# A change to a kernel

A Trainium2 kernel in Tile for eight cores. Each change is traced through the code before it is run; then its result is given, and at the end why.

## The inputs

From the reference program:

~~~python
D_MODEL = 1024
BATCH = 1
SEQ = 2048
DEPTH = 1
N_MIXERS = 4
D_FF = 4 * D_MODEL
RMS_EPS = 1e-6
CONV_KERNEL = 31
SHORT_CONV = 3
FOX_HEADS = 16
FOX_HEAD_DIM = D_MODEL // FOX_HEADS
Q_BLOCK = 128
GLA_HEADS = 4
GLA_DK = D_MODEL // 2
GLA_DV = D_MODEL
GLA_DK_HEAD = GLA_DK // GLA_HEADS
GLA_DV_HEAD = GLA_DV // GLA_HEADS
GLA_GATE_RANK = 16
GLA_TAU = 16.0
GLA_CHUNK = 64
kernel_name = "interleaved_conv_fox_gla_hybrid"
_drawn_inputs = setup_float32
def setup_float32(seed: int = 0) -> dict:
    key = jax.random.key(0)
    ks = iter(jax.random.split(key, 40))
    f32 = jnp.float32
    def nrm(shape, scale):
        return jax.random.normal(next(ks), shape, f32) * scale
    def gain(shape):
        return 1.0 + nrm(shape, 0.05)
    nA, nB, nC, nD = (_layers_of(m) for m in range(N_MIXERS))
    D = D_MODEL
    return {
        "x": nrm((BATCH, SEQ, D), 1.0),
        "mix_norm": gain((DEPTH, D)),
        "mlp_norm": gain((DEPTH, D)),
        "mlp_w1": nrm((DEPTH, D, D_FF), D ** -0.5),
        "mlp_w2": nrm((DEPTH, D_FF, D), D_FF ** -0.5),
        "a_w_in": nrm((nA, D, 2 * D), D ** -0.5),
        "a_b_in": nrm((nA, 2 * D), 0.02),
        "a_conv_w": nrm((nA, CONV_KERNEL, D), CONV_KERNEL ** -0.5),
        "a_conv_b": nrm((nA, D), 0.02),
        "a_ln_g": gain((nA, D)),
        "a_ln_b": nrm((nA, D), 0.02),
        "a_w_out": nrm((nA, D, D), D ** -0.5),
        "a_b_out": nrm((nA, D), 0.02),
        "b_w_in": nrm((nB, D, 3 * D), D ** -0.5),
        "b_conv_w": nrm((nB, SHORT_CONV, D), SHORT_CONV ** -0.5),
        "b_w_out": nrm((nB, D, D), D ** -0.5),
        "c_w_qkv": nrm((nC, D, 3 * D), D ** -0.5),
        "c_q_norm": gain((nC, FOX_HEAD_DIM)),
        "c_k_norm": gain((nC, FOX_HEAD_DIM)),
        "c_w_f": nrm((nC, D, FOX_HEADS), 0.1 * D ** -0.5),
        "c_b_f": 2.0 + nrm((nC, FOX_HEADS), 1.0),
        "c_w_out": nrm((nC, D, D), D ** -0.5),
        "d_w_in": nrm((nD, D, 2 * GLA_DK + 2 * GLA_DV), D ** -0.5),
        "d_w_g1": nrm((nD, D, GLA_GATE_RANK), D ** -0.5),
        "d_w_g2": nrm((nD, GLA_GATE_RANK, GLA_DK), GLA_GATE_RANK ** -0.5),
        "d_b_g": nrm((nD, GLA_DK), 0.02),
        "d_o_norm": gain((nD, GLA_DV_HEAD)),
        "d_w_out": nrm((nD, GLA_DV, D), GLA_DV ** -0.5),
    }
def setup_float32(seed=0):
    import zlib
    import numpy as np
    out = dict(_drawn_inputs(seed))
    spreads = {}
    factors = {'a_b_in': 4.834, 'a_conv_b': 2.802, 'a_ln_b': 5.095, 'a_b_out': 3.09}
    for name, (base, spread) in spreads.items():
        noise = np.random.default_rng([zlib.crc32(name.encode()), seed]).standard_normal(out[name].shape)
        drawn = base * np.exp(spread * noise) if base else spread * noise
        out[name] = __import__('jax').numpy.asarray(drawn.astype(out[name].dtype))
    for name, factor in factors.items():
        out[name] = (out[name] * factor).astype(out[name].dtype)
    return out
def setup_inputs():
    return {k: jnp.asarray(v).astype(jnp.bfloat16) for k, v in setup_float32(0).items()}
~~~

## The kernel

This version passes the check below.

~~~python
import concourse.bass as bass
import concourse.tile as tile
from concourse import mybir
from concourse.masks import make_identity
from concourse.replica_groups import get_cc_xor_peer_info
BF = mybir.dt.bfloat16
F32 = mybir.dt.float32
ACT = mybir.ActivationFunctionType
ALU = mybir.AluOpType
AX = mybir.AxisListType
T = 256
H = 32
N2 = 128 - H
D = 1024
KT = 8
FF = 4096
FT = 32
RW = 136
HW = 288
EPS = 1e-6
NA1 = 12
NA2 = 18
def input_shard_spec():
    return {"x": (None, ("core_a", "core_b", "hbm"), None)}
def kernel(tc, ins, outs):
    nc = tc.nc
    out = outs[0]
    ET = mybir.EngineType
    consts = tc.alloc_tile_pool(name="consts", bufs=1)
    ps = tc.alloc_tile_pool(name="ps", bufs=1, space=bass.MemoryType.PSUM)
    wres = tc.alloc_tile_pool(name="wres", bufs=1)
    early = tc.alloc_tile_pool(name="early", bufs=1)
    x_d = ins["x"][0]
    w_out_d = ins["a_w_out"][0]
    w1_d = ins["mlp_w1"][0]
    w2_d = ins["mlp_w2"][0]
    def big(shape, dt, name):
        return ps.tile(shape, dt, name=name, tag="big", bufs=5)
    x_t = [consts.tile([128, D], BF, name=f"x_t{h}") for h in range(2)]
    xh_t = early.tile([128, D], BF, name="xh_t")
    cw = early.tile([32, D], BF, name="cw")
    wz = early.tile([128, 512], BF, name="wz")
    ident = consts.tile([128, 128], BF, name="ident")
    nhalf = consts.tile([128, 2], F32, name="nhalf")
    warm = consts.tile([128, 1], F32, name="warm")
    w_in = [consts.tile([128, KT, D], BF, name=f"w_in{s}", tag=f"w_in{s}") for s in range(2)]
    wv = [ins["a_w_in"][0][:, s * D:(s + 1) * D].rearrange("(k p) c -> p k c", p=128) for s in range(2)]
    def load_win(eng, s, q, k0=0, k1=KT):
        eng.dma_start(w_in[s][:, k0:k1, q * 256:(q + 1) * 256], wv[s][:, k0:k1, q * 256:(q + 1) * 256])
    region = tc.manual_schedule(engines={ET.PE, ET.DVE, ET.Activation, ET.Pool, ET.SP})
    region.__enter__()
    nc.vector.memset(nhalf[:], -0.5)
    nc.scalar.activation(warm[:], nhalf[:, 0:1], ACT.Sigmoid)
    nc.vector.memset(cw[0:1, :], 0.0)
    nc.vector.memset(xh_t[32:64, :], 0.0)
    nc.vector.memset(xh_t[64:128, :], 0.0)
    nc.gpsimd.memset(wz[:], 1.0)
    make_identity(nc, ident[:])
    vrow_a = early.tile([24, 128], BF, name="vrow_a")
    vrow_b = early.tile([32, 128], BF, name="vrow_b")
    bo = early.tile([128, D], BF, name="bo")
    def load_row(eng, dst, src, lo, n):
        eng.dma_start(dst[lo:lo + n, :], ins[src][0].rearrange("(r c) -> r c", c=128))
    nc.sync.dma_start(x_t[0][:], x_d[128:256, :])
    nc.sync.dma_start(xh_t[0:H, :], x_d[128 - H:128, :])
    nc.sync.dma_start(cw[1:32, :], ins["a_conv_w"][0])
    load_win(nc.sync, 1, 0, 0, 4)
    load_row(nc.sync, vrow_a, "mix_norm", 0, 8)
    load_row(nc.sync, vrow_a, "a_b_in", 8, 16)
    load_win(nc.sync, 1, 0, 4, 8)
    load_win(nc.sync, 0, 0)
    load_win(nc.sync, 1, 1)
    load_win(nc.sync, 0, 1)
    for src, lo in (("a_conv_b", 0), ("a_ln_g", 8), ("a_ln_b", 16), ("mlp_norm", 24)):
        load_row(nc.sync, vrow_b, src, lo, 8)
    load_win(nc.sync, 1, 2)
    load_win(nc.sync, 0, 2)
    nc.sync.dma_start(x_t[1][:], x_d[0:128, :])
    load_win(nc.sync, 1, 3)
    load_win(nc.sync, 0, 3)
    nc.sync.dma_start(bo[:], ins["a_b_out"][0:1, :].broadcast_to([128, D]))
    w_out = wres.tile([128, KT, D], BF, name="w_out")
    wov = w_out_d.rearrange("(k p) c -> p k c", p=128)
    w1 = wres.tile([128, KT, FF], BF, name="w1")
    w1v = w1_d.rearrange("(k p) c -> p k c", p=128)
    def gated(t):
        nc.gpsimd.memset(t[0:1, 0, 0:1], 0.0)
    mk = consts.tile([128, 8], F32, name="mk")
    nc.gpsimd.memset(mk[:], 1.0)
    nc.gpsimd.memset(mk[:, 0:1], 0.0)
    mask = consts.tile([128, 1], F32, name="mask")
    pid_p = nc.gpsimd.partition_id()
    nc.gpsimd.tensor_copy(mask[:], mk[:, bass.ds(pid_p, 1)])
    def warm_pe(n):
        wp = big([128, 512], F32, "wp")
        for _ in range(n):
            nc.tensor.matmul(wp[:], wz[:, 0:128], wz[:], start=True, stop=True)
    onesf = consts.tile([128, 128], F32, name="onesf")
    nc.vector.memset(onesf[:], 1.0)
    cols = consts.tile([128, 2], BF, name="cols")
    nc.vector.memset(cols[:, 0:1], 1.0 / D)
    nc.vector.memset(cols[:, 1:2], -1.0 / D)
    ssA = consts.tile([128, 2], F32, name="ssA")
    nc.vector.memset(ssA[:], 1.0)
    identf = consts.tile([128, 128], F32, name="identf")
    nc.vector.tensor_copy(identf[:], ident[:])
    mask2 = early.tile([128, 32, 2], BF, name="mask2")
    for j in range(4):
        for m1 in range(2):
            nc.vector.tensor_copy(mask2[32 * j:32 * j + 32, :, m1], ident[32 * j:32 * j + 32, 32 * j:32 * j + 32])
    hp = [early.tile([128, 2, HW], BF, name=f"hp{q}") for q in range(4)]
    for q in range(4):
        nc.vector.memset(hp[q][:, :, HW - 1:HW], 0.0)
    wcol = early.tile([128, 32, 8], BF, name="wcol")
    warm_pe(8)
    wpss = []
    for hb in range(2):
        wps = big([128, 16, 8], F32, "wps")
        for b in range(16):
            bb = hb * 16 + b
            for j in range(4):
                nc.tensor.matmul(wps[32 * j:32 * j + 32, b, :], cw[:, bb * 32:(bb + 1) * 32],
                                 ident[0:32, 8 * j:8 * j + 8], start=True, stop=True, skip_group_check=True,
                                 tile_position=(0, 32 * j))
        wpss.append(wps)
    vec_a = consts.tile([128, 24], F32, name="vec_a")
    vec_b = consts.tile([128, 32], F32, name="vec_b")
    g_mix, b_in = vec_a[:, 0:8], vec_a[:, 8:24]
    conv_b, ln_g, ln_b, g_mlp = vec_b[:, 0:8], vec_b[:, 8:16], vec_b[:, 16:24], vec_b[:, 24:32]
    dg = early.tile([128, 32, 4, 32, 2], BF, name="dg")
    def build_dg(eng, ct):
        b0 = ct * 4
        eng.tensor_tensor(
            dg[:, b0:b0 + 4].rearrange("p b m c k -> p (b m) c k"),
            wcol[:, b0:b0 + 4, :].rearrange("p b (m k) -> p (b m) k", k=2).unsqueeze(2).broadcast_to([128, 16, 32, 2]),
            mask2[:].unsqueeze(1).broadcast_to([128, 16, 32, 2]),
            ALU.mult,
        )
    xT = [early.tile([128, T], BF, name=f"xT{k}") for k in range(KT)]
    junk = early.tile([128, D], BF, name="junk", tag="junk", bufs=2)
    junk2 = early.tile([128, D], BF, name="junk2", tag="junk", bufs=2)
    XS = 640
    HS = 384
    ssB = consts.tile([128, 2], F32, name="ssB")
    nc.vector.memset(ssB[:], 0.0)
    rA = consts.tile([128, 2], F32, name="rA")
    msA = consts.tile([128, 2], F32, name="msA")
    nc.scalar.activation(junk[:, 0:XS], x_t[0][:, 0:XS], ACT.Square, scale=1.0 / 32.0, accum_out=ssA[:, 0:1])
    nc.scalar.activation(junk2[0:H, 0:HS], xh_t[0:H, 0:HS], ACT.Square, scale=1.0 / 32.0, accum_out=ssA[0:H, 1:2])
    nc.vector.scalar_tensor_tensor(junk[:, XS:], x_t[0][:, XS:], 1.0 / D, x_t[0][:, XS:], ALU.mult, ALU.mult,
                                   accum_out=ssB[:, 0:1])
    nc.vector.scalar_tensor_tensor(junk2[0:H, HS:], xh_t[0:H, HS:], 1.0 / D, xh_t[0:H, HS:], ALU.mult, ALU.mult,
                                   accum_out=ssB[0:H, 1:2])
    nc.vector.scalar_tensor_tensor(msA[:], ssB[:], EPS, ssA[:], ALU.add, ALU.add)
    nc.gpsimd.tensor_tensor(rA[:], msA[:], nhalf[:], ALU.pow)
    nc.vector.tensor_copy(wcol[:, 0:16, :], wpss[0][:])
    build_dg(nc.gpsimd, 2)
    vps = big([128, 24], BF, "vps")
    nc.tensor.transpose(vps[:], vrow_a[:], ident[0:24, 0:24])
    nc.vector.tensor_copy(vec_a[:], vps[:])
    warm_pe(1)
    d0 = early.tile([128, 128], BF, name="d0", tag="db", bufs=3)
    nc.vector.tensor_scalar(d0[:], ident[:], rA[:, 0:1], None, ALU.mult)
    dh = early.tile([128, H], BF, name="dh")
    nc.vector.tensor_scalar(dh[:], ident[:, 0:H], rA[:, 1:2], None, ALU.mult)
    nc.vector.tensor_copy(wcol[:, 16:32, :], wpss[1][:])
    def evac_scaled(k, dst, src, g):
        if k % 2 == 0:
            nc.scalar.activation(dst, src, ACT.Copy, scale=g[:, k:k + 1])
        else:
            nc.vector.tensor_scalar(dst, src, g[:, k:k + 1], None, ALU.mult)
    def transposed(x, diag, dst, g, on_act=(0, 2, 4, 6), n=128):
        at = {}
        for ks in (on_act, [k for k in range(KT) if k not in on_act]):
            for i in range(0, len(ks), 4):
                t = big([128, 4, n], F32, "tpx")
                for m, k in enumerate(ks[i:i + 4]):
                    at[k] = t[:, m, :]
        for k in range(KT):
            nc.tensor.matmul(at[k], x[:, k * 128:(k + 1) * 128], diag[:, 0:n], start=True, stop=True)
        for k in range(KT):
            if k in on_act:
                nc.scalar.activation(dst(k), at[k], ACT.Copy, scale=g[:, k:k + 1])
            else:
                nc.vector.tensor_scalar(dst(k), at[k], g[:, k:k + 1], None, ALU.mult)
    for k4 in range(0, KT, 4):
        tps = [big([128, 2, H + 128], F32, "tp") for _ in range(2)]
        for k in range(k4, k4 + 4):
            tp = tps[k % 2][:, (k % 4) // 2, :]
            nc.tensor.matmul(tp[:, H:], x_t[0][:, k * 128:(k + 1) * 128], d0[:], start=True, stop=True)
            nc.tensor.matmul(tp[:, 0:H], xh_t[:, k * 128:(k + 1) * 128], dh[:], start=True, stop=True)
        for k in range(k4, k4 + 4):
            evac_scaled(k, xT[k][:, 0:H + 128], tps[k % 2][:, (k % 4) // 2, :], g_mix)
    build_dg(nc.gpsimd, 4)
    cs = [early.tile([128, KT, 128], BF, name=f"cs{h}", tag="cs", bufs=2) for h in range(2)]
    R = {}
    ST = {}
    def p1(h, ct):
        c0, n = (0, H + 128) if h == 0 else (H + 128, N2)
        ag = {}
        for s in (1, 0):
            p = big([128, n], F32, "p1")
            for k in range(KT):
                nc.tensor.matmul(p[:], w_in[s][:, k, ct * 128:(ct + 1) * 128], xT[k][:, c0:c0 + n],
                                 start=(k == 0), stop=(k == KT - 1))
            ag[s] = p
        return ag
    def glu(h, ct, ag):
        n = H + 128 if h == 0 else N2
        u = 127 if h == 0 else 31
        sg = early.tile([128, n], BF, name="sg", tag="sg", bufs=2)
        nc.scalar.activation(sg[:], ag[1][:], ACT.Sigmoid, bias=b_in[:, 8 + ct:9 + ct])
        nc.vector.scalar_tensor_tensor(hp[ct // 2][:, ct % 2, u:u + n], ag[0][:], b_in[:, ct:ct + 1], sg[:],
                                       ALU.add, ALU.mult)
    hs = [early.tile([128, 4, H], BF, name=f"hs{e}") for e in range(2)]
    ha = [early.tile([128, 8, 4, H], BF, name=f"ha{e}") for e in range(2)]
    def send_halo(cc, e):
        for q in (2 * e, 2 * e + 1):
            nc.gpsimd.tensor_copy(hs[e][:, (q % 2) * 2:(q % 2) * 2 + 2, :], hp[q][:, :, HW - 1 - H:HW - 1])
        inc = cc.remote_dma_broadcast_einops(ha[e][:].rearrange("p r c t -> p r (c t)"),
                                             hs[e][:].rearrange("p c t -> p (c t)"), remote_sem=cc.sems[e],
                                             repeat="R p f -> S p R f")
        cc.wait_inc(cc.sems[e], inc, acquire=[ha[e][:]])
    def take_halo(e, slot, mask):
        for q in (2 * e, 2 * e + 1):
            src = ha[e][:, bass.ds(slot, 1), (q % 2) * 2:(q % 2) * 2 + 2, 1:H].rearrange("p o c t -> p (o c) t")
            nc.gpsimd.tensor_scalar(hp[q][:, :, 0:H - 1], src, mask[:], None, ALU.mult)
    def copies(h, q):
        r = early.tile([128, 4, 2, RW], BF, name="r_t", tag="r_t", bufs=3)
        R[h, q] = r
        for i in range(4):
            for j in range(4):
                u0 = 128 * (1 - h) + 8 * j
                src = hp[q][32 * i:32 * i + 32, :, u0:u0 + RW]
                dst = r[32 * j:32 * j + 32, i, :, :]
                if j == 0 and i < 3:
                    nc.scalar.copy(dst, src)
                elif h == 1 and j == 3:
                    nc.gpsimd.tensor_copy(dst, src)
                else:
                    nc.vector.tensor_copy(dst, src)
    SQ = {}
    def conv(h, q, last=False):
        r = R[h, q]
        cp = big([128, 2, 128], F32, "cpl") if last else ps.tile([128, 2, 128], F32, name="cp", tag="cv", bufs=1)
        for e in range(2):
            ct = 2 * q + e
            for m in range(8):
                for i in range(4):
                    nc.tensor.matmul(cp[32 * i:32 * i + 32, e, :], dg[:, ct * 4 + i, m // 2, :, m % 2],
                                     r[:, i, e, m:m + 128], start=(m == 0), stop=(m == 7), skip_group_check=True,
                                     tile_position=(0, 32 * i))
        for e in range(2):
            ct = 2 * q + e
            nc.scalar.activation(cs[h][:, ct, :], cp[:, e, :], ACT.Identity, bias=conv_b[:, ct:ct + 1])
            sq = early.tile([128, 128], BF, name="sq", tag="sq", bufs=4)
            if (h, q) in ((0, 3), (1, 2), (1, 3)):
                SQ[h, ct] = sq
                continue
            nc.scalar.activation(sq[:], cp[:, e, :], ACT.Square, bias=conv_b[:, ct:ct + 1])
            SQ[h, ct] = sq
    def squares(h, q):
        for ct in (2 * q, 2 * q + 1):
            nc.vector.tensor_tensor(SQ[h, ct][:], cs[h][:, ct, :], cs[h][:, ct, :], ALU.mult)
    def stats(h, q):
        if q == 0:
            ST[h] = [ps.tile([128, 2], F32, name=f"st{s}", tag="st", bufs=2) for s in range(2)]
        for ct in (2 * q, 2 * q + 1):
            nc.tensor.matmul(ST[h][0][:], cs[h][:, ct, :], cols[:], start=(ct == 0), stop=(ct == KT - 1))
            nc.tensor.matmul(ST[h][1][:, 0:1], SQ[h, ct][:], cols[:, 0:1], start=(ct == 0), stop=(ct == KT - 1))
    LN = {}
    def ln_a(h):
        st0, st1 = ST[h]
        nm2e = consts.tile([128, 1], F32, name=f"nm2e{h}")
        nc.vector.tensor_scalar(nm2e[:], st0[:, 0:1], st0[:, 1:2], EPS, ALU.mult, ALU.add)
        var = consts.tile([128, 1], F32, name=f"var{h}")
        nc.vector.tensor_scalar(var[:], st1[:, 0:1], nm2e[:], None, ALU.add)
        rs = consts.tile([128, 1], F32, name=f"rs{h}")
        nc.gpsimd.tensor_tensor(rs[:], var[:], nhalf[:, 0:1], ALU.pow)
        dm = early.tile([128, 128], F32, name="dm", tag="dm", bufs=2)
        nc.vector.tensor_scalar(dm[:], identf[:], st0[:, 0:1], None, ALU.mult)
        ds = early.tile([128, 128], F32, name="ds", tag="dm", bufs=2)
        nc.vector.tensor_scalar(ds[:], identf[:], rs[:], None, ALU.mult)
        LN[h] = [dm, ds, early.tile([128, KT, 128], F32, name="z", tag="z", bufs=1), early.tile([128, KT, 128], BF, name="zn", tag="zn", bufs=1)]
    def ln_spread(h, w):
        b = big([128, 128], F32, "mb")
        nc.tensor.matmul(b[:], onesf[:], LN[h][w][:], start=True, stop=True)
        LN[h][w] = b
    def ln_z(h, w, c):
        sl = slice(c * 2, c * 2 + 2)
        z, b = LN[h][2], LN[h][w][:].unsqueeze(1).broadcast_to([128, 2, 128])
        if w == 0:
            nc.vector.tensor_tensor(z[:, sl, :], cs[h][:, sl, :], b, ALU.subtract)
        else:
            nc.vector.tensor_tensor(LN[h][3][:, sl, :], z[:, sl, :], b, ALU.mult)
    yt = [early.tile([128, KT, 128], BF, name=f"y{h}") for h in range(2)]
    zb = early.tile([128, KT, 128], BF, name="zb")
    def ln_affine(h, c):
        for ct in (2 * c, 2 * c + 1):
            eng = nc.gpsimd if c < 2 else nc.vector
            eng.tensor_scalar(zb[:, ct, :], LN[h][3][:, ct, :], ln_g[:, ct:ct + 1], ln_b[:, ct:ct + 1],
                                    ALU.mult, ALU.add)
    def ln_gate(h, c):
        sl = slice(c * 2, c * 2 + 2)
        sz = early.tile([128, 2, 128], BF, name="sz", tag="sz", bufs=2)
        nc.scalar.activation(sz[:], zb[:, sl, :], ACT.Sigmoid)
        nc.vector.tensor_tensor(yt[h][:, sl, :], zb[:, sl, :], sz[:], ALU.mult)
    def ln_silu(h, c):
        sl = slice(c * 2, c * 2 + 2)
        nc.scalar.activation(yt[h][:, sl, :], zb[:, sl, :], ACT.Silu)
    x1 = [consts.tile([128, D], F32, name=f"x1{h}") for h in range(2)]
    x2T = [consts.tile([128, T], BF, name=f"x2T{k}") for k in range(KT)]
    XC = ((0, 512), (512, 256), (768, 256))
    RM = {}
    def wout(h):
        xc = early.tile([128, D], BF, name="xc", tag="xc", bufs=2)
        ss = consts.tile([128, 3], F32, name=f"ssm{h}")
        jk = early.tile([128, D], BF, name="jk", tag="junk", bufs=2)
        ms = consts.tile([128, 1], F32, name=f"ms{h}")
        ms2 = consts.tile([128, 1], F32, name=f"msb{h}")
        for c, (c0, n) in enumerate(XC):
            p = big([128, n], F32, "po")
            for k in range(KT):
                nc.tensor.matmul(p[:], yt[h][:, k, :], w_out[:, k, c0:c0 + n], start=(k == 0), stop=(k == KT - 1))
            sl = slice(c0, c0 + n)
            nc.vector.tensor_tensor(x1[h][:, sl], p[:], x1[h][:, sl], ALU.add)
            nc.scalar.activation(jk[:, sl], x1[h][:, sl], ACT.Square, scale=1.0 / 32.0, accum_out=ss[:, c:c + 1])
            if c == 2:
                nc.vector.tensor_scalar(ms[:], ss[:, 0:1], ss[:, 1:2], EPS, ALU.add, ALU.add)
            nc.gpsimd.tensor_copy(xc[:, sl], x1[h][:, sl])
        nc.vector.tensor_scalar(ms2[:], ms[:], ss[:, 2:3], None, ALU.add)
        r = consts.tile([128, 1], F32, name=f"r2{h}")
        nc.gpsimd.tensor_tensor(r[:], ms2[:], nhalf[:, 0:1], ALU.pow)
        RM[h] = (xc, r)
    def diag2(h):
        xc, r = RM[h]
        d2 = early.tile([128, 128], BF, name="d2", tag="db", bufs=3)
        nc.vector.tensor_scalar(d2[:], ident[:], r[:], None, ALU.mult)
        RM[h] = (xc, d2)
    def x2t(h, on_act):
        xc, d2 = RM[h]
        transposed(xc, d2, lambda k: x2T[k][:, h * 128:(h + 1) * 128], g_mlp, on_act)
    coll = tc.collective(replica_groups=[list(range(8))], shared_outs=[ha[0][:], ha[1][:]], sems=2)
    cch = coll.__enter__()
    for ct in range(KT):
        ag = p1(0, ct)
        glu(0, ct, ag)
        if ct == 5:
            d1 = early.tile([128, 128], BF, name="d1", tag="db", bufs=3)
            nc.vector.tensor_scalar(d1[:], ident[:], r1[:], None, ALU.mult)
        if ct % 2:
            copies(0, ct // 2)
        if ct in (0, 2):
            build_dg(nc.vector, {0: 1, 2: 3}[ct])
        if ct == 0:
            build_dg(nc.vector, 0)
        if ct == 1:
            build_dg(nc.gpsimd, 6)
            build_dg(nc.gpsimd, 5)
        if ct == 2:
            vps2 = big([128, 32], BF, "vps2")
            nc.tensor.transpose(vps2[:], vrow_b[:], ident[0:32, 0:32])
            nc.vector.tensor_copy(vec_b[:], vps2[:])
        if ct == 4:
            ss1 = consts.tile([128, 1], F32, name="ss1")
            jk = early.tile([128, D], BF, name="jk1", tag="junk", bufs=2)
            nc.scalar.activation(jk[:], x_t[1][:], ACT.Square, scale=1.0 / 32.0, accum_out=ss1[:])
            ms1 = consts.tile([128, 1], F32, name="ms1")
            nc.vector.tensor_scalar(ms1[:], ss1[:], EPS, None, ALU.add)
            send_halo(cch, 0)
            gated(w_out)
            r1 = consts.tile([128, 1], F32, name="r1")
            nc.gpsimd.tensor_tensor(r1[:], ms1[:], nhalf[:, 0:1], ALU.pow)
            build_dg(nc.gpsimd, 7)
            for q in range(2):
                nc.sync.dma_start(w_out[:, q * 4:(q + 1) * 4, :], wov[:, q * 4:(q + 1) * 4, :])
        if ct == 7:
            take_halo(0, (pid_p + 7) % 8, mask)
            send_halo(cch, 1)
            gated(w1)
            for q in range(8):
                nc.sync.dma_start(w1[:, :, q * 512:(q + 1) * 512], w1v[:, :, q * 512:(q + 1) * 512])
            nc.gpsimd.tensor_tensor(x1[0][:], x_t[0][:], bo[:], ALU.add)
        if ct == 6:
            stats(0, 0)
        if ct >= 3 and ct % 2:
            conv(0, (ct - 3) // 2)
        if ct == 6:
            transposed(x_t[1], d1, lambda k: xT[k][:, H + 128:], g_mix, n=N2)
    for ct in range(KT):
        ag = p1(1, ct)
        glu(1, ct, ag)
        if ct == 0:
            stats(0, 1)
        if ct == 1:
            copies(1, 0)
            stats(0, 2)
            conv(0, 3)
            squares(0, 3)
        if ct == 2:
            stats(0, 3)
            ln_a(0)
        if ct == 3:
            ln_spread(0, 0)
            conv(1, 0)
            ln_spread(0, 1)
            for c in range(4):
                ln_z(0, 0, c)
            copies(1, 1)
        if ct == 4:
            take_halo(1, (pid_p + 7) % 8, mask)
            coll.__exit__(None, None, None)
            for c in range(4):
                ln_z(0, 1, c)
            for c in range(4):
                ln_affine(0, c)
            ln_gate(0, 0)
            ln_gate(0, 1)
        if ct == 5:
            stats(1, 0)
            conv(1, 1)
            copies(1, 2)
            ln_gate(0, 2)
            ln_gate(0, 3)
        if ct == 7:
            nc.scalar.activation(warm[:], nhalf[:, 0:1], ACT.Silu)
            copies(1, 3)
            nc.gpsimd.tensor_tensor(x1[1][:], x_t[1][:], bo[:], ALU.add)
    wout(0)
    stats(1, 1)
    conv(1, 2)
    squares(1, 2)
    conv(1, 3, last=True)
    diag2(0)
    squares(1, 3)
    x2t(0, (0, 3, 6))
    stats(1, 2)
    stats(1, 3)
    ln_a(1)
    hT = consts.tile([128, FT, T], BF, name="hT", tag="w_in0")
    def mlp1(f, t0, n):
        p = big([128, n], F32, "pm")
        for k in range(KT):
            nc.tensor.matmul(p[:], w1[:, k, f * 128:(f + 1) * 128], x2T[k][:, t0:t0 + n], start=(k == 0),
                             stop=(k == KT - 1))
        rl = consts.tile([128, n], BF, name="rl", tag=f"rl{n}", bufs=8 if n == 128 else 3)
        nc.scalar.activation(rl[:], p[:], ACT.Relu)
        nc.vector.tensor_tensor(hT[:, f, t0:t0 + n], rl[:], rl[:], ALU.mult)
    for f in range(NA1):
        mlp1(f, 0, 128)
        if f == 1:
            ln_spread(1, 0)
        if f == 2:
            ln_spread(1, 1)
            for c in range(4):
                ln_z(1, 0, c)
            for c in range(4):
                ln_z(1, 1, c)
            for c in range(4):
                ln_affine(1, c)
        if NA1 - 5 <= f < NA1 - 1:
            ln_silu(1, f - NA1 + 5)
    wout(1)
    diag2(1)
    for f in range(NA1, NA2):
        if f == NA2 - 2:
            x2t(1, (0, 2, 4, 6))
        mlp1(f, 0, 128)
    region.__exit__(None, None, None)
    early.release()
    late = tc.alloc_tile_pool(name="late", bufs=1)
    w2 = late.tile([128, FT, D], BF, name="w2")
    w2v = w2_d.rearrange("(k p) c -> p k c", p=128)
    for q in range(8):
        nc.sync.dma_start(w2[:, q * 4:(q + 1) * 4, :], w2v[:, q * 4:(q + 1) * 4, :])
    for f in range(NA2):
        mlp1(f, 128, 128)
    for f in range(NA2, FT):
        mlp1(f, 0, T)
    land = w1[:, :, 0:2 * D].rearrange("p r (h c) -> p r h c", h=2)
    ov = out[0].rearrange("(r h p) c -> h p r c", r=8, h=2)
    chunks = ((0, 0, 512), (0, 512, 512), (1, 0, 512), (1, 512, 256), (1, 768, 128), (1, 896, 128))
    with tc.collective(replica_groups=[list(range(8))], shared_outs=[w1[:]], sems=len(chunks)) as cc:
        for i, (h, c0, n) in enumerate(chunks):
            p = big([128, n], F32, "pf")
            for f in range(FT):
                nc.tensor.matmul(p[:], hT[:, f, h * 128:(h + 1) * 128], w2[:, f, c0:c0 + n],
                                 start=(f == 0), stop=(f == FT - 1))
            ob = late.tile([128, n], BF, name=f"ob{i}")
            nc.vector.tensor_tensor(ob[:], p[:], x1[h][:, c0:c0 + n], ALU.add)
            nc.scalar.dma_start(ov[1 - h][:, 0, c0:c0 + n], ob[:])
            for arm in tc.SwitchCoreId([ET.Pool], n=256):
                rank = arm.logical % 8
                if rank:
                    to0 = get_cc_xor_peer_info(arm.logical, xor_bit=rank, node_id_4=arm.node_id_4)
                    cc.remote_dma(land[:, rank, h, c0:c0 + n], ob[:], remote_sem=cc.sems[i],
                                  pid=to0.peer_pid, routing_id=to0.peer_routing_id,
                                  dma_engine_mask=to0.peer_dma_mask)
                else:
                    if i == 0:
                        cc.wait_entry_barrier(synchronizes=[w1[:]])
                    inc = sum(bin(get_cc_xor_peer_info(arm.logical + r, xor_bit=r,
                                                       node_id_4=arm.node_id_4).peer_dma_mask).count("1")
                              for r in range(1, 8))
                    cc.wait_inc(cc.sems[i], inc, acquire=[land[:, 1:, h, c0:c0 + n]])
            nc.sync.dma_start(ov[1 - h][:, 1:, c0:c0 + n], land[:, 1:, h, c0:c0 + n])
    late.release()
    wres.release()
    ps.release()
    consts.release()
~~~

## The check

Each version is built for the chip and then run in the instruction-level simulator with its race detector on. The run must end, and the outputs must be finite and agree with the reference within bounds. A version can fail by a data race, a semaphore race, a deadlock, NaN or inf, wrong values, a read of memory that it has not written, or a refusal by the build. The simulator fills memory that was never written with NaN and refuses most reads of bytes that still belong to an earlier tile. Tile gives a tile its slot at its first write; tiles of one tag take their slots in the order in which the code first writes them, while other ready work may be reordered; a deadlock over slots is found when the kernel is built.

## Change 1, to the kernel above

~~~diff
--- before.py
+++ after.py
@@ -15,11 +15,10 @@
 KT = 8
 FF = 4096
 FT = 32
-RW = 136
 HW = 288
 EPS = 1e-6
-NA1 = 12
-NA2 = 18
+NA1 = 13
+NA2 = 19
 def input_shard_spec():
     return {"x": (None, ("core_a", "core_b", "hbm"), None)}
 def kernel(tc, ins, outs):
@@ -35,7 +34,7 @@
     w1_d = ins["mlp_w1"][0]
     w2_d = ins["mlp_w2"][0]
     def big(shape, dt, name):
-        return ps.tile(shape, dt, name=name, tag="big", bufs=5)
+        return ps.tile(shape, dt, name=name, tag="big", bufs=4)
     x_t = [consts.tile([128, D], BF, name=f"x_t{h}") for h in range(2)]
     xh_t = early.tile([128, D], BF, name="xh_t")
     cw = early.tile([32, D], BF, name="cw")
@@ -57,8 +56,9 @@
     nc.gpsimd.memset(wz[:], 1.0)
     make_identity(nc, ident[:])
     vrow_a = early.tile([24, 128], BF, name="vrow_a")
-    vrow_b = early.tile([32, 128], BF, name="vrow_b")
+    vrow_b = early.tile([24, 128], BF, name="vrow_b")
     bo = early.tile([128, D], BF, name="bo")
+    cb = early.tile([128, D], BF, name="cb")
     def load_row(eng, dst, src, lo, n):
         eng.dma_start(dst[lo:lo + n, :], ins[src][0].rearrange("(r c) -> r c", c=128))
     nc.sync.dma_start(x_t[0][:], x_d[128:256, :])
@@ -71,8 +71,9 @@
     load_win(nc.sync, 0, 0)
     load_win(nc.sync, 1, 1)
     load_win(nc.sync, 0, 1)
-    for src, lo in (("a_conv_b", 0), ("a_ln_g", 8), ("a_ln_b", 16), ("mlp_norm", 24)):
+    for src, lo in (("a_ln_g", 0), ("a_ln_b", 8), ("mlp_norm", 16)):
         load_row(nc.sync, vrow_b, src, lo, 8)
+    nc.sync.dma_start(cb[:], ins["a_conv_b"][0:1, :].broadcast_to([128, D]))
     load_win(nc.sync, 1, 2)
     load_win(nc.sync, 0, 2)
     nc.sync.dma_start(x_t[1][:], x_d[0:128, :])
@@ -95,15 +96,8 @@
         wp = big([128, 512], F32, "wp")
         for _ in range(n):
             nc.tensor.matmul(wp[:], wz[:, 0:128], wz[:], start=True, stop=True)
-    onesf = consts.tile([128, 128], F32, name="onesf")
-    nc.vector.memset(onesf[:], 1.0)
-    cols = consts.tile([128, 2], BF, name="cols")
-    nc.vector.memset(cols[:, 0:1], 1.0 / D)
-    nc.vector.memset(cols[:, 1:2], -1.0 / D)
     ssA = consts.tile([128, 2], F32, name="ssA")
     nc.vector.memset(ssA[:], 1.0)
-    identf = consts.tile([128, 128], F32, name="identf")
-    nc.vector.tensor_copy(identf[:], ident[:])
     mask2 = early.tile([128, 32, 2], BF, name="mask2")
     for j in range(4):
         for m1 in range(2):
@@ -111,28 +105,20 @@
     hp = [early.tile([128, 2, HW], BF, name=f"hp{q}") for q in range(4)]
     for q in range(4):
         nc.vector.memset(hp[q][:, :, HW - 1:HW], 0.0)
-    wcol = early.tile([128, 32, 8], BF, name="wcol")
+    wcol = early.tile([128, KT, 32], BF, name="wcol")
     warm_pe(8)
-    wpss = []
-    for hb in range(2):
-        wps = big([128, 16, 8], F32, "wps")
-        for b in range(16):
-            bb = hb * 16 + b
-            for j in range(4):
-                nc.tensor.matmul(wps[32 * j:32 * j + 32, b, :], cw[:, bb * 32:(bb + 1) * 32],
-                                 ident[0:32, 8 * j:8 * j + 8], start=True, stop=True, skip_group_check=True,
-                                 tile_position=(0, 32 * j))
-        wpss.append(wps)
+    wps = big([128, KT, 32], F32, "wps")
+    for ct in range(KT):
+        nc.tensor.matmul(wps[:, ct, :], cw[:, ct * 128:(ct + 1) * 128], ident[0:32, 0:32], start=True, stop=True)
     vec_a = consts.tile([128, 24], F32, name="vec_a")
-    vec_b = consts.tile([128, 32], F32, name="vec_b")
+    vec_b = consts.tile([128, 24], F32, name="vec_b")
     g_mix, b_in = vec_a[:, 0:8], vec_a[:, 8:24]
-    conv_b, ln_g, ln_b, g_mlp = vec_b[:, 0:8], vec_b[:, 8:16], vec_b[:, 16:24], vec_b[:, 24:32]
-    dg = early.tile([128, 32, 4, 32, 2], BF, name="dg")
+    ln_g, ln_b, g_mlp = vec_b[:, 0:8], vec_b[:, 8:16], vec_b[:, 16:24]
+    dg = early.tile([128, KT, 16, 32, 2], BF, name="dg")
     def build_dg(eng, ct):
-        b0 = ct * 4
         eng.tensor_tensor(
-            dg[:, b0:b0 + 4].rearrange("p b m c k -> p (b m) c k"),
-            wcol[:, b0:b0 + 4, :].rearrange("p b (m k) -> p (b m) k", k=2).unsqueeze(2).broadcast_to([128, 16, 32, 2]),
+            dg[:, ct],
+            wcol[:, ct, :].rearrange("p (m k) -> p m k", k=2).unsqueeze(2).broadcast_to([128, 16, 32, 2]),
             mask2[:].unsqueeze(1).broadcast_to([128, 16, 32, 2]),
             ALU.mult,
         )
@@ -153,7 +139,7 @@
                                    accum_out=ssB[0:H, 1:2])
     nc.vector.scalar_tensor_tensor(msA[:], ssB[:], EPS, ssA[:], ALU.add, ALU.add)
     nc.gpsimd.tensor_tensor(rA[:], msA[:], nhalf[:], ALU.pow)
-    nc.vector.tensor_copy(wcol[:, 0:16, :], wpss[0][:])
+    nc.vector.tensor_copy(wcol[:], wps[:])
     build_dg(nc.gpsimd, 2)
     vps = big([128, 24], BF, "vps")
     nc.tensor.transpose(vps[:], vrow_a[:], ident[0:24, 0:24])
@@ -163,7 +149,6 @@
     nc.vector.tensor_scalar(d0[:], ident[:], rA[:, 0:1], None, ALU.mult)
     dh = early.tile([128, H], BF, name="dh")
     nc.vector.tensor_scalar(dh[:], ident[:, 0:H], rA[:, 1:2], None, ALU.mult)
-    nc.vector.tensor_copy(wcol[:, 16:32, :], wpss[1][:])
     def evac_scaled(k, dst, src, g):
         if k % 2 == 0:
             nc.scalar.activation(dst, src, ACT.Copy, scale=g[:, k:k + 1])
@@ -191,10 +176,9 @@
             nc.tensor.matmul(tp[:, 0:H], xh_t[:, k * 128:(k + 1) * 128], dh[:], start=True, stop=True)
         for k in range(k4, k4 + 4):
             evac_scaled(k, xT[k][:, 0:H + 128], tps[k % 2][:, (k % 4) // 2, :], g_mix)
+    build_dg(nc.gpsimd, 3)
     build_dg(nc.gpsimd, 4)
-    cs = [early.tile([128, KT, 128], BF, name=f"cs{h}", tag="cs", bufs=2) for h in range(2)]
-    R = {}
-    ST = {}
+    build_dg(nc.gpsimd, 5)
     def p1(h, ct):
         c0, n = (0, H + 128) if h == 0 else (H + 128, N2)
         ag = {}
@@ -225,89 +209,72 @@
         for q in (2 * e, 2 * e + 1):
             src = ha[e][:, bass.ds(slot, 1), (q % 2) * 2:(q % 2) * 2 + 2, 1:H].rearrange("p o c t -> p (o c) t")
             nc.gpsimd.tensor_scalar(hp[q][:, :, 0:H - 1], src, mask[:], None, ALU.mult)
-    def copies(h, q):
-        r = early.tile([128, 4, 2, RW], BF, name="r_t", tag="r_t", bufs=3)
-        R[h, q] = r
-        for i in range(4):
-            for j in range(4):
-                u0 = 128 * (1 - h) + 8 * j
-                src = hp[q][32 * i:32 * i + 32, :, u0:u0 + RW]
-                dst = r[32 * j:32 * j + 32, i, :, :]
-                if j == 0 and i < 3:
-                    nc.scalar.copy(dst, src)
-                elif h == 1 and j == 3:
-                    nc.gpsimd.tensor_copy(dst, src)
-                else:
-                    nc.vector.tensor_copy(dst, src)
-    SQ = {}
-    def conv(h, q, last=False):
-        r = R[h, q]
-        cp = big([128, 2, 128], F32, "cpl") if last else ps.tile([128, 2, 128], F32, name="cp", tag="cv", bufs=1)
+    XS1 = [early.tile([128, D], BF, name=f"xs{h}") for h in range(2)]
+    ST = [early.tile([128, 4, 6], F32, name=f"st{h}") for h in range(2)]
+    PT = {}
+    def conv(h, q):
+        cp = ps.tile([128, 4, 512], F32, name="cp", tag="cv", bufs=1)
         for e in range(2):
             ct = 2 * q + e
             for m in range(8):
-                for i in range(4):
-                    nc.tensor.matmul(cp[32 * i:32 * i + 32, e, :], dg[:, ct * 4 + i, m // 2, :, m % 2],
-                                     r[:, i, e, m:m + 128], start=(m == 0), stop=(m == 7), skip_group_check=True,
-                                     tile_position=(0, 32 * i))
+                for j in range(4):
+                    for i in range(4):
+                        u = 8 * j + m
+                        sl = slice(32 * i, 32 * i + 32)
+                        u0 = 128 * (1 - h) + u
+                        nc.tensor.matmul(cp[32 * j:32 * j + 32, i, e * 128:(e + 1) * 128], dg[sl, ct, u // 2, :, u % 2],
+                                         hp[q][sl, e, u0:u0 + 128], start=(m == 0), stop=(m == 7),
+                                         skip_group_check=True, tile_position=(32 * i, 32 * j))
+        pt = early.tile([128, 4, 256], BF, name="pt", tag="pt", bufs=2)
+        nc.scalar.copy(pt[:, 0:2, :], cp[:, 0:2, 0:256])
+        nc.vector.tensor_copy(pt[:, 2:4, :], cp[:, 2:4, 0:256])
+        PT[h, q] = pt
+    def gather(h, q):
+        pt = PT[h, q]
+        p = big([128, 256], F32, "cg")
         for e in range(2):
-            ct = 2 * q + e
-            nc.scalar.activation(cs[h][:, ct, :], cp[:, e, :], ACT.Identity, bias=conv_b[:, ct:ct + 1])
-            sq = early.tile([128, 128], BF, name="sq", tag="sq", bufs=4)
-            if (h, q) in ((0, 3), (1, 2), (1, 3)):
-                SQ[h, ct] = sq
-                continue
-            nc.scalar.activation(sq[:], cp[:, e, :], ACT.Square, bias=conv_b[:, ct:ct + 1])
-            SQ[h, ct] = sq
-    def squares(h, q):
-        for ct in (2 * q, 2 * q + 1):
-            nc.vector.tensor_tensor(SQ[h, ct][:], cs[h][:, ct, :], cs[h][:, ct, :], ALU.mult)
-    def stats(h, q):
-        if q == 0:
-            ST[h] = [ps.tile([128, 2], F32, name=f"st{s}", tag="st", bufs=2) for s in range(2)]
-        for ct in (2 * q, 2 * q + 1):
-            nc.tensor.matmul(ST[h][0][:], cs[h][:, ct, :], cols[:], start=(ct == 0), stop=(ct == KT - 1))
-            nc.tensor.matmul(ST[h][1][:, 0:1], SQ[h, ct][:], cols[:, 0:1], start=(ct == 0), stop=(ct == KT - 1))
+            for i in range(4):
+                nc.tensor.matmul(p[:, (4 * e + i) * 32:(4 * e + i) * 32 + 32], pt[:, i, e * 128:(e + 1) * 128],
+                                 mask2[:, :, 0], start=True, stop=True, skip_group_check=True)
+        sl = slice(q * 256, (q + 1) * 256)
+        nc.vector.tensor_tensor(XS1[h][:, sl], p[:], cb[:, sl], ALU.add)
+        nc.vector.bn_stats(ST[h][:, q, :], XS1[h][:, sl])
     LN = {}
-    def ln_a(h):
-        st0, st1 = ST[h]
-        nm2e = consts.tile([128, 1], F32, name=f"nm2e{h}")
-        nc.vector.tensor_scalar(nm2e[:], st0[:, 0:1], st0[:, 1:2], EPS, ALU.mult, ALU.add)
-        var = consts.tile([128, 1], F32, name=f"var{h}")
-        nc.vector.tensor_scalar(var[:], st1[:, 0:1], nm2e[:], None, ALU.add)
+    def ln_norm(h):
+        mv = consts.tile([128, 2], F32, name=f"mv{h}")
+        nc.vector.bn_aggr(mv[:], ST[h][:])
         rs = consts.tile([128, 1], F32, name=f"rs{h}")
-        nc.gpsimd.tensor_tensor(rs[:], var[:], nhalf[:, 0:1], ALU.pow)
-        dm = early.tile([128, 128], F32, name="dm", tag="dm", bufs=2)
-        nc.vector.tensor_scalar(dm[:], identf[:], st0[:, 0:1], None, ALU.mult)
-        ds = early.tile([128, 128], F32, name="ds", tag="dm", bufs=2)
-        nc.vector.tensor_scalar(ds[:], identf[:], rs[:], None, ALU.mult)
-        LN[h] = [dm, ds, early.tile([128, KT, 128], F32, name="z", tag="z", bufs=1), early.tile([128, KT, 128], BF, name="zn", tag="zn", bufs=1)]
-    def ln_spread(h, w):
-        b = big([128, 128], F32, "mb")
-        nc.tensor.matmul(b[:], onesf[:], LN[h][w][:], start=True, stop=True)
-        LN[h][w] = b
-    def ln_z(h, w, c):
-        sl = slice(c * 2, c * 2 + 2)
-        z, b = LN[h][2], LN[h][w][:].unsqueeze(1).broadcast_to([128, 2, 128])
-        if w == 0:
-            nc.vector.tensor_tensor(z[:, sl, :], cs[h][:, sl, :], b, ALU.subtract)
-        else:
-            nc.vector.tensor_tensor(LN[h][3][:, sl, :], z[:, sl, :], b, ALU.mult)
+        nc.gpsimd.tensor_scalar(rs[:], mv[:, 1:2], EPS, -0.5, ALU.add, ALU.pow)
+        nmr = consts.tile([128, 1], F32, name=f"nmr{h}")
+        zn = early.tile([128, D], BF, name="zn", tag="zn", bufs=1)
+        nc.vector.scalar_tensor_tensor(nmr[:], mv[:, 0:1], -1.0, rs[:], ALU.mult, ALU.mult)
+        nc.vector.tensor_scalar(zn[:, 0:512], XS1[h][:, 0:512], mv[:, 0:1], rs[:], ALU.subtract, ALU.mult)
+        nc.scalar.activation(zn[:, 512:], XS1[h][:, 512:], ACT.Identity, scale=rs[:], bias=nmr[:])
+        LN[h] = zn
+    def ln_turn(h):
+        zn, LN[h] = LN[h], []
+        for c in range(2):
+            t = big([128, 4, 128], F32, "tz")
+            for i in range(4):
+                ct = 4 * c + i
+                nc.tensor.matmul(t[:, i, :], zn[:, ct * 128:(ct + 1) * 128], ident[:], start=True, stop=True)
+            LN[h].append(t)
     yt = [early.tile([128, KT, 128], BF, name=f"y{h}") for h in range(2)]
     zb = early.tile([128, KT, 128], BF, name="zb")
-    def ln_affine(h, c):
-        for ct in (2 * c, 2 * c + 1):
-            eng = nc.gpsimd if c < 2 else nc.vector
-            eng.tensor_scalar(zb[:, ct, :], LN[h][3][:, ct, :], ln_g[:, ct:ct + 1], ln_b[:, ct:ct + 1],
+    def ln_affine(h):
+        for i in range(4):
+            nc.scalar.activation(zb[:, i, :], LN[h][0][:, i, :], ACT.Identity, scale=ln_g[:, i:i + 1], bias=ln_b[:, i:i + 1])
+            ct = 4 + i
+            nc.vector.tensor_scalar(zb[:, ct, :], LN[h][1][:, i, :], ln_g[:, ct:ct + 1], ln_b[:, ct:ct + 1],
                                     ALU.mult, ALU.add)
     def ln_gate(h, c):
-        sl = slice(c * 2, c * 2 + 2)
-        sz = early.tile([128, 2, 128], BF, name="sz", tag="sz", bufs=2)
+        sl = slice(c * 4, c * 4 + 4)
+        sz = early.tile([128, 4, 128], BF, name="sz", tag="sz", bufs=2)
         nc.scalar.activation(sz[:], zb[:, sl, :], ACT.Sigmoid)
         nc.vector.tensor_tensor(yt[h][:, sl, :], zb[:, sl, :], sz[:], ALU.mult)
-    def ln_silu(h, c):
-        sl = slice(c * 2, c * 2 + 2)
-        nc.scalar.activation(yt[h][:, sl, :], zb[:, sl, :], ACT.Silu)
+    def ln_silu(h, ct):
+        nc.scalar.activation(yt[h][:, ct, :], LN[h][ct // 4][:, ct % 4, :], ACT.Silu, scale=ln_g[:, ct:ct + 1],
+                             bias=ln_b[:, ct:ct + 1])
     x1 = [consts.tile([128, D], F32, name=f"x1{h}") for h in range(2)]
     x2T = [consts.tile([128, T], BF, name=f"x2T{k}") for k in range(KT)]
     XC = ((0, 512), (512, 256), (768, 256))
@@ -345,35 +312,31 @@
     for ct in range(KT):
         ag = p1(0, ct)
         glu(0, ct, ag)
-        if ct == 5:
-            d1 = early.tile([128, 128], BF, name="d1", tag="db", bufs=3)
-            nc.vector.tensor_scalar(d1[:], ident[:], r1[:], None, ALU.mult)
-        if ct % 2:
-            copies(0, ct // 2)
-        if ct in (0, 2):
-            build_dg(nc.vector, {0: 1, 2: 3}[ct])
-        if ct == 0:
-            build_dg(nc.vector, 0)
-        if ct == 1:
-            build_dg(nc.gpsimd, 6)
-            build_dg(nc.gpsimd, 5)
+        if ct < 2:
+            build_dg(nc.vector, ct)
         if ct == 2:
-            vps2 = big([128, 32], BF, "vps2")
-            nc.tensor.transpose(vps2[:], vrow_b[:], ident[0:32, 0:32])
+            vps2 = big([128, 24], BF, "vps2")
+            nc.tensor.transpose(vps2[:], vrow_b[:], ident[0:24, 0:24])
             nc.vector.tensor_copy(vec_b[:], vps2[:])
+        if ct in (2, 4, 6):
+            conv(0, ct // 2 - 1)
+        if ct in (3, 5, 7):
+            gather(0, ct // 2 - 1)
         if ct == 4:
             ss1 = consts.tile([128, 1], F32, name="ss1")
             jk = early.tile([128, D], BF, name="jk1", tag="junk", bufs=2)
             nc.scalar.activation(jk[:], x_t[1][:], ACT.Square, scale=1.0 / 32.0, accum_out=ss1[:])
-            ms1 = consts.tile([128, 1], F32, name="ms1")
-            nc.vector.tensor_scalar(ms1[:], ss1[:], EPS, None, ALU.add)
             send_halo(cch, 0)
             gated(w_out)
-            r1 = consts.tile([128, 1], F32, name="r1")
-            nc.gpsimd.tensor_tensor(r1[:], ms1[:], nhalf[:, 0:1], ALU.pow)
-            build_dg(nc.gpsimd, 7)
             for q in range(2):
                 nc.sync.dma_start(w_out[:, q * 4:(q + 1) * 4, :], wov[:, q * 4:(q + 1) * 4, :])
+            r1 = consts.tile([128, 1], F32, name="r1")
+            nc.gpsimd.tensor_scalar(r1[:], ss1[:], EPS, -0.5, ALU.add, ALU.pow)
+            build_dg(nc.gpsimd, 6)
+            build_dg(nc.gpsimd, 7)
+        if ct == 5:
+            d1 = early.tile([128, 128], BF, name="d1", tag="db", bufs=3)
+            nc.vector.tensor_scalar(d1[:], ident[:], r1[:], None, ALU.mult)
         if ct == 7:
             take_halo(0, (pid_p + 7) % 8, mask)
             send_halo(cch, 1)
@@ -381,62 +344,37 @@
             for q in range(8):
                 nc.sync.dma_start(w1[:, :, q * 512:(q + 1) * 512], w1v[:, :, q * 512:(q + 1) * 512])
             nc.gpsimd.tensor_tensor(x1[0][:], x_t[0][:], bo[:], ALU.add)
-        if ct == 6:
-            stats(0, 0)
-        if ct >= 3 and ct % 2:
-            conv(0, (ct - 3) // 2)
-        if ct == 6:
             transposed(x_t[1], d1, lambda k: xT[k][:, H + 128:], g_mix, n=N2)
     for ct in range(KT):
         ag = p1(1, ct)
         glu(1, ct, ag)
         if ct == 0:
-            stats(0, 1)
+            conv(0, 3)
         if ct == 1:
-            copies(1, 0)
-            stats(0, 2)
-            conv(0, 3)
-            squares(0, 3)
-        if ct == 2:
-            stats(0, 3)
-            ln_a(0)
-        if ct == 3:
-            ln_spread(0, 0)
-            conv(1, 0)
-            ln_spread(0, 1)
-            for c in range(4):
-                ln_z(0, 0, c)
-            copies(1, 1)
-        if ct == 4:
+            gather(0, 3)
+            ln_norm(0)
             take_halo(1, (pid_p + 7) % 8, mask)
             coll.__exit__(None, None, None)
-            for c in range(4):
-                ln_z(0, 1, c)
-            for c in range(4):
-                ln_affine(0, c)
+        if ct in (2, 4):
+            conv(1, ct // 2 - 1)
+        if ct in (3, 5):
+            gather(1, ct // 2 - 1)
+        if ct == 3:
+            ln_turn(0)
+            ln_affine(0)
+        if ct == 4:
             ln_gate(0, 0)
             ln_gate(0, 1)
-        if ct == 5:
-            stats(1, 0)
-            conv(1, 1)
-            copies(1, 2)
-            ln_gate(0, 2)
-            ln_gate(0, 3)
         if ct == 7:
             nc.scalar.activation(warm[:], nhalf[:, 0:1], ACT.Silu)
-            copies(1, 3)
-            nc.gpsimd.tensor_tensor(x1[1][:], x_t[1][:], bo[:], ALU.add)
     wout(0)
-    stats(1, 1)
     conv(1, 2)
-    squares(1, 2)
-    conv(1, 3, last=True)
+    gather(1, 2)
+    conv(1, 3)
     diag2(0)
-    squares(1, 3)
     x2t(0, (0, 3, 6))
-    stats(1, 2)
-    stats(1, 3)
-    ln_a(1)
+    gather(1, 3)
+    ln_norm(1)
     hT = consts.tile([128, FT, T], BF, name="hT", tag="w_in0")
     def mlp1(f, t0, n):
         p = big([128, n], F32, "pm")
@@ -448,18 +386,11 @@
         nc.vector.tensor_tensor(hT[:, f, t0:t0 + n], rl[:], rl[:], ALU.mult)
     for f in range(NA1):
         mlp1(f, 0, 128)
-        if f == 1:
-            ln_spread(1, 0)
-        if f == 2:
-            ln_spread(1, 1)
-            for c in range(4):
-                ln_z(1, 0, c)
-            for c in range(4):
-                ln_z(1, 1, c)
-            for c in range(4):
-                ln_affine(1, c)
-        if NA1 - 5 <= f < NA1 - 1:
-            ln_silu(1, f - NA1 + 5)
+        if f == 3:
+            nc.gpsimd.tensor_tensor(x1[1][:], x_t[1][:], bo[:], ALU.add)
+            ln_turn(1)
+        if 3 <= f < 11:
+            ln_silu(1, f - 3)
     wout(1)
     diag2(1)
     for f in range(NA1, NA2):
~~~

### Trace

1. The hunks in order.
   - Constants: RW is removed, NA1 becomes 13 and NA2 becomes 19.
   - `big` drops from 5 to 4 PSUM buffers.
   - `vrow_b` and `vec_b` shrink to 24 rows and columns. `cb` takes the broadcast `a_conv_b`.
   - `onesf`, `cols` and `identf` go.
   - `wcol` becomes [128, 8, 32], filled from one `wps`. `dg` becomes [128, 8, 16, 32, 2].
   - `copies`, `squares`, `stats`, `ln_a`, `ln_spread` and `ln_z` go. `conv` into a four-bank `cp`, `pt`, `gather`, `ln_norm` and `ln_turn` come; `ln_affine`, `ln_gate` and `ln_silu` are rewritten.
   - Loop bodies: the order of `build_dg`, `conv`, `gather`, `take_halo(1, ...)`, `coll.__exit__`, `transposed` and the `x1[1]` add moves. `ms1` goes.

2. PSUM space. `cp` is [128, 4, 512] F32: 4 x 2 KiB, four banks, tag "cv", bufs=1. `big` has 4 one-bank slots. The "st" tag is gone, so the total is 8 banks, the whole 16 KiB. The largest `big` tiles, `tz` [128, 4, 128] F32 and `wp` [128, 512] F32 among them, are exactly 2 KiB; `wps` is 8*32*4 = 1024 bytes. It fits.

3. SBUF growth. Gone from `early`: `r_t` 3*2176 = 6528 bytes, `cs` 4096, `z` 4096, `dm` 1024, `sq` 1024. New: `XS1` 4096, `pt` 2*2048 = 4096, `cb` 2048, `sz` +1024, `ST` 192. The sum shrinks.

4. Are the weights the same taps? `wps[:, ct, :]` is `cw[:, ct*128...]` transposed through `ident[0:32, 0:32]`, so `wcol[p, ct, u]` = cw[u, ct*128+p], with row 0 zeroed. `build_dg` views 32 taps as 16x2 and multiplies by `mask2`, giving `dg[p, ct, u//2, c, u%2]` = tap u where p mod 32 = c. `mask2` is written on all 128 partitions for both m1. Output and both inputs have shape [128, 16, 32, 2].

5. Conv by hand. For j=0, m=0: u=0. For j=1, m=3: u=11, dg pair 5, parity 1. For j=3, m=7: u=31, pair 15, parity 1. Operands start at partition 32i and the output at 32j, matching `tile_position=(32 * i, 32 * j)`. With h=0 the last window is 159..286; `glu(0, ...)` wrote 127..286. With h=1 windows run 0..158: 0..30 by `take_halo`, 31..126 by `glu(1, ...)`, 127 on by h=0. No unwritten column is read.

6. Can different row tiles collide in a bank? The Trainium skill's PSUM page says two TensorE writes from different row tiles may not share a bank and quadrant at once. The bank index is i, the row-tile index, so bank 0 sees only row tile 0, up to bank 3 with row tile 3; the j values take separate quadrants. Full-array matmuls write only `big` slots. This access is kept apart by `cp[32 * j:32 * j + 32, i, ...]`.

7. Accumulation bits. For bank i, quadrant j, e=0 runs m=0..7, then e=1 starts at m=0 and clears the bits. By then the e=0 group is finished, and clearing leaves data alone. Every column 0..255 of all four banks is written before the `pt` copies. ACT reads banks 0 and 1, DVE banks 2 and 3, so those copies do not meet.

8. Does `gather` restore order? Output row t is the sum over partitions 32j+c of `pt` times `mask2[:, :, 0]`, which adds the four j partials for channel c. Column (4e+i)*32+c plus 256q is channel q*256+e*128+i*32+c, matching `cb[:, sl]`. The matmuls use disjoint columns of one bank and each is a complete group, so repeated start flags lose nothing.

9. Layer norm. Each `bn_stats` covers 256 channels into `ST[h][:, q, :]`; four equal groups feed `bn_aggr`, so `mv` is mean and variance over 1024. `rs` is (var+EPS)^-0.5 on Pool, with SBUF operands only. DVE's half is (x-mean)*rs; ACT's half is rs*x + nmr with nmr = -mean*rs. Both scalars are F32 [128, 1]. `ln_turn` multiplies `zn` by `ident`, giving channels on partitions, and `ln_affine`, `ln_silu` index g and b by channel tile.

10. Vectors. `vrow_b` rows 0, 8, 16 hold g, b and `mlp_norm`; the transpose uses a 24x24 identity and the slices of `vec_b` agree. No removed name is used in the remaining lines: `cols` and `identf` served only the deleted functions.

11. Is every dg built before use? Tiles 0 and 1 are built at ct=0 and 1, and conv(0,0) comes at ct=2. Tiles 2, 3, 4, 5 precede the loop. Tiles 6 and 7 are issued at ct=4, conv(0,3) in the second loop. `conv(0, q)` at ct=2q+2 follows `glu(0, 2q+1)`. conv(1,0) and conv(1,1) at ct=2 and 4 follow glu(1,1), glu(1,3) and `take_halo(0, ...)`; conv(1,2) and conv(1,3) come after the loop and after `take_halo(1, ...)`.

12. Collective. `send_halo(cch, 1)` stays at ct=7, after `glu(0, 7)`. `take_halo(1, ...)` moves to second-loop ct=1, still after its `wait_inc`, with the exit behind it. Both sends precede the takes on every core. Pool's `r1` still follows `send_halo(cch, 0)` and waits only on ACT's `ss1`, and DVE's `d1` comes at ct=5. No cycle forms there.

13. Slots of `big`: can four starve? `x2t(0, (0, 3, 6))` holds 3 tiles (3 channels, then 4 and 1), within 4. `transposed` at ct=7 holds 2. `ln_turn(0)` is emptied at once by `ln_affine(0)`. The long hold is `ln_turn(1)` at f=3: `tz0` is read by `ln_silu` at f=3..6 and `tz1` at f=7..10.

14. With both held, pm(4) and pm(5) take the two other slots. pm(6) needs a slot: Relu(4) on ACT has freed pm(4)'s. Would it instead be bound to `tz0`'s slot? In that case PE would wait for the `ln_silu` at f=6, which sits behind Relu(6) on ACT, a cycle. Slots come from a free pool, not a fixed rotation, so the freed pm slot serves and the cycle does not close.

15. Other reuse. `cp` bufs=1: conv(1,3) waits for the `pt` copies of conv(1,2), which need nothing later. `pt` bufs=2 never has more than two open, and `zn` bufs=1 is read by `ln_turn(0)` before `ln_norm(1)`. `x1[1]` is filled at f=3, before `wout(1)`, while `bo` lives. For the MLP, 0..18 run on each half and 19..31 on both, covering all 32; `x2t(1, ...)` at f=17 precedes every use of the second half.

16. Weighing. No certain fault was met. The riskiest new access is the 16-tile conv, which is closed by the bank index i equalling the row tile; next comes the slot hold of step 14, resting on free-pool allocation. The forecast is a pass, with a small remainder for a slot deadlock or an operand refusal in `bn_aggr` or Pool's `pow`.

Verdict before the run: it passes the check (chance of passing: 81 in 100).

### Result

The version was refused by the build.

~~~text
AssertionError: tensor_scalar on nc.gpsimd: op0=add and op1=pow must each be one of bypass, add, subtract, mult, max, min, is_equal, is_gt, is_ge, is_le, is_lt, the Pool engine's TENSOR_SCALAR op set (neuron-cc: NCC_IXCG966 "Instruction engine check failed (Pool)"; a bit-vector op pair is a Vector-engine-only form there, NCC_IBIR766). not_equal and the bit-vector ops run on nc.vector.tensor_scalar; divide, pow, mod and abs_max on neither engine's tensor_scalar
~~~

## Trying a fix

The message refuses a `tensor_scalar` on `nc.gpsimd` with op0=add and op1=pow. The op set that it prints has add but no pow, so op1 is the fault; it also names pow as absent from either engine's `tensor_scalar`, so a move to DVE would not help. Change 1 introduced the pair twice. The first to be traced is `r1`, at ct == 4 of the first loop; the second is `rs` in `ln_norm`, called later. Before the change both were a DVE add or sum followed by Pool's `tensor_tensor` with `nhalf` and pow, the form still accepted for `rA`. A repair can supply the sum with EPS as its own [128, 1] F32 tile and raise it that way, at both places. Step 9 checked the formula and memory, and step 16 left only a small remainder for Pool's `pow`.

~~~diff
--- before.py
+++ after.py
@@ -245,5 +245,7 @@
         nc.vector.bn_aggr(mv[:], ST[h][:])
         rs = consts.tile([128, 1], F32, name=f"rs{h}")
-        nc.gpsimd.tensor_scalar(rs[:], mv[:, 1:2], EPS, -0.5, ALU.add, ALU.pow)
+        var = consts.tile([128, 1], F32, name=f"var{h}")
+        nc.vector.tensor_scalar(var[:], mv[:, 1:2], EPS, None, ALU.add)
+        nc.gpsimd.tensor_tensor(rs[:], var[:], nhalf[:, 0:1], ALU.pow)
         nmr = consts.tile([128, 1], F32, name=f"nmr{h}")
         zn = early.tile([128, D], BF, name="zn", tag="zn", bufs=1)
@@ -332,5 +334,7 @@
                 nc.sync.dma_start(w_out[:, q * 4:(q + 1) * 4, :], wov[:, q * 4:(q + 1) * 4, :])
             r1 = consts.tile([128, 1], F32, name="r1")
-            nc.gpsimd.tensor_scalar(r1[:], ss1[:], EPS, -0.5, ALU.add, ALU.pow)
+            ms1 = consts.tile([128, 1], F32, name="ms1")
+            nc.vector.tensor_scalar(ms1[:], ss1[:], EPS, None, ALU.add)
+            nc.gpsimd.tensor_tensor(r1[:], ms1[:], nhalf[:, 0:1], ALU.pow)
             build_dg(nc.gpsimd, 6)
             build_dg(nc.gpsimd, 7)
~~~

Both refused pairs become a single add on DVE and a Pool `tensor_tensor` pow, a form that the kernel already builds for `rA`. Three tiles of one F32 per partition join `consts`, far less than the change frees. The DVE add before `r1` waits only for ACT's `ss1`, and `var` follows `bn_aggr`, so no cycle arises. The build stopped before `bn_aggr`, the four `big` slots and the collective's new order were tried; a fault hidden there is the main risk. Chance of passing: 80 in 100.

The patched version passed the check.

The run confirms that splitting both fused instructions removes the refusal and that the forecast's hidden risks did not stop the check; the patched version was not run on a chip. The patch cures the fault and gives up only the fusion: each place now has an add on DVE and a power on Pool. The two hunks were tried together, so neither is proven alone. No other printed line has the refused form.

## Why change 1 failed

The deciding rule comes from the message: each op of a Pool `tensor_scalar` is judged against that instruction's own op set, whatever other Pool instructions accept. Before the change these lines were protected because Pool raised to the power only through `tensor_tensor` against `nhalf`.

On a chip. The build refuses this version, so no program exists and nothing reaches a chip.

The trace in hindsight. Step 9 went wrong at "`rs` is (var+EPS)^-0.5 on Pool, with SBUF operands only." It checked memory and arithmetic and left open whether the instruction takes that op. Step 12 passed over the twin `r1` line by looking only at its ordering, and step 16 named "Pool's `pow`" as a remainder without testing it. The diff itself gave the warning: each `pow` of the passing kernel is a `tensor_tensor` against the constant tile `nhalf`, and the change replaced two of these by a fused form used nowhere else. That pattern makes the form doubtful, though the op list itself is printed only in the message.

Step 12 is also inexact where it says "Both sends precede the takes on every core": at `ct == 7` the line `take_halo(0, (pid_p + 7) % 8, mask)` stands before `send_halo(cch, 1)`. What holds, and is enough, is that each send precedes the take of its own slot. Steps 6 and 7, on the banks and accumulation bits of the conv, hold, and the patched version, which shares those lines, passed.

To carry over. When a change fuses two instructions into one `tensor_scalar` on Pool, check each of its two ops against that instruction's own op set; that a Pool `tensor_tensor` takes `pow` does not make it legal in a `tensor_scalar`, and by the message a `tensor_scalar` on DVE does not take it either.
